# A change to a kernel

A Trainium2 kernel in Tile. Each change is traced through the code before it is run; then its result is given, and at the end why.

## The inputs

From the reference program:

~~~python
D_MODEL = 1024
BATCH = 1
SEQ = 256
DEPTH = 2
N_MIXERS = 4
EPS = 1e-6
Q_BLOCK = 128
CHUNK = 128
MLA_HEADS = 8
MLA_NOPE = 128
MLA_ROPE = 64
MLA_V = 128
MLA_Q_LORA = 384
MLA_KV_LORA = 256
ROPE_THETA = 10000.0
DIFF_HEADS = 8
DIFF_HD = D_MODEL // (2 * DIFF_HEADS)
MLSTM_HEADS = 8
MLSTM_QK = D_MODEL // 2 // MLSTM_HEADS
MLSTM_V = D_MODEL // MLSTM_HEADS
RET_HEADS = D_MODEL // 256
RET_QK = 256
RET_V = 2 * D_MODEL // RET_HEADS
FFN_HIDDEN = 2816
CONV_W = 3
DEPTH_2 = 1
HEAD_DIM = 64
MOBA_HEADS = 8
MOBA_BLOCK = 256
MOBA_TOPK = 3
DSA_HEADS = 8
DSA_MAX_TOPK = 256
IDX_HEADS = 8
IDX_DIM = 64
N_GROUPS = 4
EXPERTS_PER_GROUP = 8
N_EXPERTS = N_GROUPS * EXPERTS_PER_GROUP
EXPERT_TOPK = 2
EXPERT_FF = 512
DISPATCH_BLOCK = 256
Q_CHUNK = 128
RMS_EPS = 1e-6
NEG = -1e30
MOBA_WIDTH = MOBA_HEADS * HEAD_DIM
DSA_WIDTH = DSA_HEADS * HEAD_DIM
IDX_SCALE = (IDX_HEADS * IDX_DIM) ** -0.5
IN_COLS = sum(IN_SIZES)
SPLIT_POINTS = tuple(int(v) for v in np.cumsum(IN_SIZES)[:-1])
def setup_inputs(seed=0):
    out = dict(first_inputs(seed))
    for name, value in second_inputs(seed + 1).items():
        if name != "x":
            out[name + "_2"] = value
    return out
def setup_inputs(seed=0):
    import zlib
    import numpy as np
    out = dict(_drawn_inputs(seed))
    spreads = {}
    factors = {'ffn_conv_b': 3.262,
     'diff_subln_g': 3.859,
     'g_mix_2': 4.96,
     'g_ffn_2': 4.033,
     'b_group_2': 8.0,
     'b_expert_2': 8.0,
     'g_final_2': 2.836}
    for name, (base, spread) in spreads.items():
        noise = np.random.default_rng([zlib.crc32(name.encode()), seed]).standard_normal(out[name].shape)
        drawn = base * np.exp(spread * noise) if base else spread * noise
        out[name] = __import__('jax').numpy.asarray(drawn.astype(out[name].dtype))
    for name, factor in factors.items():
        out[name] = (out[name] * factor).astype(out[name].dtype)
    return out
~~~

## The kernel

This version passes the check below. Parts that the changes do not touch are left out, as marked.

~~~python
import itertools
import math
from contextlib import ExitStack, contextmanager
import numpy as np
import concourse.bass as bass
import concourse.tile as tile
from concourse import mybir
from concourse._compat import with_exitstack
FT = mybir.dt.float32
FR = mybir.dt.float32r
BF = mybir.dt.bfloat16
I32 = mybir.dt.int32
# ... lines 13 to 19 left out
T = 256
# ... lines 21 to 47 left out
class Net:
# ... lines 49 to 55 left out
        self.wp = pool("wp")
# ... lines 57 to 65 left out
    def ps(self, shape=(512,)):
        return self.t(self.pp, (512,), FT, "ps", 8)
    def acc(self):
        return [self.ps() for _ in range(2)]
    def small(self, n, tag=None, dt=FT, bufs=None):
# ... lines 71 to 73 left out
    def wload(self, src, shape):
# ... lines 75 to 77 left out
        t = self.t(self.wp, (n,), FT, "w", self.NW)
# ... lines 79 to 85 left out
    def pair(self, n, pool=None, tag="w", bufs=None):
        return [self.t(pool or self.sw, (n,), FR, tag + z, bufs or self.NS) for z in "hl"]
    def wsplit(self, raw, n, *where, eng=None, later=False):
        hi, lo = self.pair(n, *where)
# ... lines 90 to 96 left out
        self.nc.scalar.activation(v(hi), raw, AF.Copy)
        low = lambda: (eng or self.nc.vector).tensor_sub(v(lo), raw, v(hi).bitcast(FT))
        if later:
            return (hi, lo), low
        low()
        return hi, lo
    def mm3(self, out, a, b, start, stop):
        mm = self.nc.tensor.matmul
        mm(out, a[0], b[0], start=start, stop=False)
        mm(out, a[0], b[1], start=False, stop=False)
        mm(out, a[1], b[0], start=False, stop=stop)
    def bcast(self, pool, src, n=D, tag="gb"):
        t = self.t(pool, (n,), FT, tag, 1)
# ... lines 110 to 160 left out
    def settled(self):
        with ExitStack() as s:
            for x in self.after:
                s.enter_context(self.tc.issue_after(x))
            yield
    def evac(self, ps, hi, lo):
        a = self.nc.scalar.activation(hi, ps, AF.Copy)
        d = self.nc.vector.tensor_sub(lo, ps, hi.bitcast(FT))
        return a.ins, d.ins
    def transposed(self, y, n, hi, lo, b):
        for k0 in range(0, n, 4):
# ... lines 172 to 177 left out
            x = self.evac(pv, sl(hi), sl(lo))
# ... lines 179 to 181 left out
    def gain(self, src, eng=None):
        self.gp = self.t(self.dp, (D,), FT, "gain", 1)
# ... lines 184 to 186 left out
    def gained(self, b, eng):
        w = [self.t(self.np, (512,), FT, f"nu{n}", 2) for n in range(2)]
        for n in range(2):
            if eng[n]:
                sl = slice(n * 512, (n + 1) * 512)
# ... lines 192 to 195 left out
    def diag(self, r):
        dg = self.t(self.np, (128,), FT, "dg", 2)
# ... lines 198 to 204 left out
    def spun(self, w, r):
        self.nc.vector.tensor_scalar(w[0], w[0], r, None, op0=OP.mult)
        self.nc.scalar.activation(w[1], w[1], AF.Copy, scale=r)
# ... lines 208 to 211 left out
    def hi(self, q, xT, b, i):
        return self.nc.scalar.activation(xT[0][:, 4 * i:4 * i + 4, b * 128:(b + 1) * 128], q[i], AF.Copy)
    def lo(self, q, xT, b, i):
        sl = lambda x: x[:, 4 * i:4 * i + 4, b * 128:(b + 1) * 128]
        return self.nc.vector.tensor_sub(sl(xT[1]), q[i], sl(xT[0]).bitcast(FT))
    def both(self, q, xT, b):
        for i in range(2):
            a, d = self.hi(q, xT, b, i), self.lo(q, xT, b, i)
        self.after = [x.ins for x in (self.pool_ins, a, d)]
    def first(self, gnext):
        nc = self.nc
        xT = self.xt()
        with self.phase("np") as self.np, self.ordered():
# ... lines 225 to 227 left out
            for b in range(2):
                for i, p in enumerate(self.halves(self.h[:, b])):
                    self.square(p, s[b], i)
                self.rstd_begin(s[b])
                dg.append(self.diag(self.rstd_end(s[b])))
                w.append(self.gained(b, ((nc.gpsimd, nc.gpsimd), (nc.vector, nc.vector))[b]))
# ... lines 234 to 238 left out
    def finish(self, accs, g, gnext, work, steady=True):
        nc, v, h = self.nc, self.nc.vector, self.h
        sl = [slice(0, 512), slice(512, 1024)]
# ... lines 242 to 247 left out
        with self.ordered():
            sa, sh, u = [[self.small(8) for _ in range(2)] for _ in range(2)] + [[[None, None], [None, None]]]
            def mul(b, n):
                u[b][n] = self.t(self.np, (512,), FT, f"nu{n}", 2)
# ... lines 252 to 277 left out
            for i in range(2):
                self.hi(q0, xT, 0, i)
# ... lines 280 to 283 left out
            for i in range(2):
                self.lo(q0, xT, 0, i)
# ... lines 286 to 293 left out
            for i in range(2):
                a = self.hi(q1, xT, 1, i)
                early(xT, 1, i, 0)
                d = self.lo(q1, xT, 1, i)
                early(xT, 1, i, 1)
            self.after = [x.ins for x in (self.pool_ins, a, d)]
# ... lines 300 to 309 left out
    def out_mm(self, ks, bs=(0, 1), ns=(0, 1)):
# ... lines 311 to 314 left out
        for b in bs:
            for n in ns:
                for k in ks:
                    a = [x[:, k, b * 128:(b + 1) * 128] for x in aT]
                    self.mm3(accs[b][n], a, [x[:, n * 512:(n + 1) * 512] for x in pieces[k]], k == 0, k == 7)
# ... lines 320 to 342 left out
    def setup(self):
        nc = self.nc
        self.tiles, self.head, self.begun = [], None, None
        self.eps = self.small(1, "eps", bufs=1)
        nc.gpsimd.memset(self.eps, EPS)
        keep = lambda shape, tag, dt=FT: self.t(self.cp, shape, dt, tag, 1)
# ... lines 349 to 351 left out
        self.h = self.t(self.hp, (2, D), FT, "h", 1)
# ... lines 353 to 355 left out
        c = self.t(self.cp, (C_PM,), FT, "consts", 1)
        nc.sync.dma_start(c, self.ins["consts"][:, :C_PM])
        nc.sync.dma_start(self.h[:, 1], xv[:, 1])
        self.dense = self.t(self.dp, (C_N - C_COS,), FT, "dense", 1)
# ... lines 360 to 365 left out
    def pipe(n, *stages, drain=()):
        state = {}
        for t in range(n + len(stages) - 1):
            if 0 <= t - n < len(drain):
                drain[t - n]()
            for lag, stage in enumerate(stages):
                if 0 <= t - lag < n:
                    state[t - lag] = stage(t - lag, state.get(t - lag))
    def late_consts(self):
        raw = self.t(self.lp, (2, 128), FT, "raw", 1)
        for t, at, n in ((raw.rearrange("p a b -> p (a b)"), C_TRI, 256), (self.dense, C_COS, C_N - C_COS)):
            self.nc.sync.dma_start(t, self.ins["consts"][:, at:at + n])
        self.nc.gpsimd.tensor_copy(self.ranks, raw)
    def A(self, shape, tag, dt=FT, bufs=1):
        return self.t(self.ap, shape, dt, tag, bufs)
    def zeroed(self, tag):
        z = self.A((T,), "rw", bufs=2)
        out = [self.pair(T, self.ap, f"{tag}{j}", 1) for j in range(2)]
        self.nc.gpsimd.memset(z, 0.0)
        for j in range(2):
            r = slice(64 * (1 - j), 64 * (1 - j) + 64)
# ... lines 387 to 389 left out
    def rope_split(self, ps, out):
        v = self.nc.vector
        u = self.A((T,), "ru")
        def put(w):
            v.tensor_add(u, u, w)
            for j, (hi, lo) in enumerate(out):
                r = slice(64 * j, 64 * j + 64) if len(out) > 1 else slice(0, 128)
                self.nc.scalar.activation(hi[r], u[r], AF.Copy)
                v.tensor_sub(lo[r], u[r], hi[r].bitcast(FT))
        return self.rope_from(ps, u, True, put)
    def rope_from(self, ps, out, later=False, put=None):
        nc = self.nc
        u = out
        w = self.A((T,), "rw", bufs=2)
        nc.scalar.activation(u, ps, AF.Copy)
        for q in range(4):
            a, b = 32 * q, 32 * (q ^ 1)
            nc.scalar.activation(w[a:a + 32], ps[b:b + 32], AF.Copy)
        nc.gpsimd.tensor_mul(u, u, self.cos)
        nc.gpsimd.tensor_mul(w, w, self.sin)
        if put:
            return lambda: put(w)
# ... lines 412 to 414 left out
    def mla_begin(self):
        nc = self.nc
        w = lambda n: self.ins[n][0]
        t = [self.t(self.wp, (4096,), FT, "w", self.NW) for _ in range(2)]
# ... lines 419 to 427 left out
    def mla_split(self, j, *where):
        out = []
        for i, n in ((0, 768), (1, 640)):
            raw = self.lat_w[i][:, j * n:(j + 1) * n]
            hi, lo = where[i] if len(where) > i else self.pair(n)
            self.nc.scalar.activation(hi, raw, AF.Copy)
            self.nc.vector.tensor_sub(lo, raw, hi.bitcast(FT))
            out.append((hi, lo))
        self.lat[j] = out
    def mla(self, xT):
        nc, ins, A = self.nc, self.ins, self.A
        w = lambda n: ins[n][0]
        tu, tq = self.mla_w
        gq, gk = self.gl
        for g in self.gl:
            nc.gpsimd.tensor_scalar(g, g, -0.5, None, op0=OP.mult)
        with self.phase("mla") as self.ap:
            cq = [A((3, T), f"cq{i}", FR) for i in range(2)]
            ck = [A((2, T), f"ck{i}", FR) for i in range(2)]
            kr = self.zeroed("kr")
            accs = [self.acc() for _ in range(2)]
            def latent(b, ks, parts=(0, 1)):
                for k in ks:
                    a = [x[:, k, b * 128:(b + 1) * 128] for x in xT]
                    for i in parts:
                        n = (384, 320)[i]
                        self.mm3(accs[b][i][:, :n], a, [x[:, k % 2 * n:(k % 2 + 1) * n] for x in self.lat[k // 2][i]], k == 0, k == 7)
            for j in range(2):
                if j:
                    self.mla_split(j)
                for b in range(2):
                    latent(b, (2 * j, 2 * j + 1))
            big = [A((2048,), t, FR).rearrange("p (z n) -> p z n", z=2) for t in ("kn", "v")]
            part = lambda x, n: [x[:, z, :n] for z in range(2)]
            self.mla_split(2, part(A((2048,), "vl", FR).rearrange("p (z n) -> p z n", z=2), 768))
            self.mla_split(3, part(big[0], 768), part(big[1], 640))
            kvp = {}
            def kv_split(q, k):
                kvp[q, k], low = self.wsplit(tu[:, k * 2048 + q * 1024:k * 2048 + (q + 1) * 1024], 1024, later=True)
                return low
            kv_split(0, 0)()
            kv_low = kv_split(0, 1)
            pkr = self.ps()
            ys = A((2048,), "knl").rearrange("p (b n) -> p b n", b=2)
            yr = [A((T,), "qrh", bufs=2) for _ in range(2)]
            yq = [A((2 * T,), "P", bufs=2) for _ in range(2)]
            class Norm:
                def __init__(n, i):
                    n.i, n.w, n.g = i, (384, 256)[i], (gq, gk)[i]
                    n.y = [ys[:, b, :n.w] if i else yq[b][:, :n.w] for b in range(2)]
                    n.p = [accs[b][i][:, :n.w] for b in range(2)]
                    n.s = self.small(2)
                def square(n, b):
                    nc.scalar.activation(n.y[b], n.p[b], AF.Square, accum_out=n.s[:, b:b + 1], scale=math.sqrt(384 / n.w))
                def root(n):
                    v = nc.vector
                    x, r, n.y1, t = [self.small(2) for _ in range(4)]
                    nc.scalar.activation(r, n.s, AF.Sqrt, scale=1.0 / 384.0, bias=self.eps)
                    v.tensor_scalar(x, n.s, 1.0 / 384.0, EPS, op0=OP.mult, op1=OP.add)
                    v.reciprocal(n.y1, r)
                    v.tensor_mul(t, n.y1, n.y1)
                    v.tensor_mul(t, t, x)
                    v.scalar_tensor_tensor(n.y1, t, -3.0, n.y1, op0=OP.add, op1=OP.mult)
                    for b in range(2):
                        v.scalar_tensor_tensor(n.y[b], n.p[b], n.y1[:, b:b + 1], n.g, op0=OP.mult, op1=OP.mult)
            def rope_rows(b):
                z = yr[b].rearrange("p (w z c d) -> p w z c d", w=2, z=2, c=2)
                src = accs[b][1][:, 256:320].rearrange("p (c d) -> p c d", c=2)
                for j in range(2):
                    nc.scalar.activation(z[:, 0, j], src, AF.Copy)
                    for c in range(2):
                        nc.scalar.activation(z[:, 1, j, c], src[:, 1 - c], AF.Copy)
            def turned_kv(b):
                r = self.transposed(ys[:, b, :256], 2, ck[0], ck[1], b)
                for w in range(2):
                    nc.tensor.transpose(pkr[:, w * T + b * 128:w * T + (b + 1) * 128], yr[b][:, w * 128:(w + 1) * 128], self.ident)
                return r
            def turned_q(b):
                return self.transposed(yq[b], 3, cq[0], cq[1], b)
            def value(q, b):
                p = self.ps()
                for k in range(2):
                    wv = [x.rearrange("p (h c) -> p h c", h=4)[:, :, 128:] for x in kvp[q, k]]
                    self.mm3(p.rearrange("p (h c) -> p h c", h=4), [x[:, k, b * 128:(b + 1) * 128] for x in ck], wv, k == 0, k == 1)
                return p
            def key(q, hh):
                p = self.ps()
                for k in range(2):
                    self.mm3(p[:, :T], [x[:, hh * 256:hh * 256 + 128] for x in kvp[q, k]], [x[:, k, :] for x in ck], k == 0, k == 1)
                self.evac(p[:, :T], *[x[:, 4 * q + hh] for x in kn])
            def value_out(q, b):
                self.evac(value(q, b), *[x[:, b, q * 512:(q + 1) * 512] for x in v])
            for b in range(2):
# ... lines 521 to 539 stand in the diff
                nkv.square(1)
                nkv.root()
                kv_low()
                for b in range(2):
                    rope_rows(b)
                latent(0, range(4, 8), (0,))
# ... lines 546 to 552 stand in the diff
                first, lows = zip(*rope_weights(0, 0, True))
                kn = [x.rearrange("p (h t) -> p h t", h=8) for x in self.split_tiles(2048, "kn")]
                v = [x.rearrange("p (b d) -> p b d", b=2) for x in self.split_tiles(2048, "v")]
                value_out(0, 0)
                for hh in range(3):
                    key(0, hh)
                turned_q(0)
# ... lines 560 to 591 stand in the diff
                sc = self.ps().rearrange("p (b k) -> p b k", b=2)
                for b in range(2):
                    bs = slice(b * 128, (b + 1) * 128)
                    self.mm3(sc[:, b], [x[:, bs] for x in qn], [x[:, hd] for x in kn], True, False)
                    self.mm3(sc[:, b], [x[:, bs] for x in qr], kr[hd % 2], False, True)
                mx = self.small(2)
                nc.vector.reduce_max(mx, sc, axis=AX.X)
                nc.vector.tensor_scalar(mx, mx, -scale, None, op0=OP.mult)
                pb = A((2, T), "P", bufs=2)
                sm = self.small(2)
                for b in range(2):
                    nc.scalar.activation(pb[:, b], sc[:, b], AF.Exp, scale=scale, bias=mx[:, b:b + 1], accum_out=sm[:, b:b + 1])
                rc = self.small(2)
                self.positive = sm[:, 0:1]
                nc.vector.reciprocal(rc, sm)
                for b in range(2):
                    nc.vector.tensor_scalar(pb[:, b], pb[:, b], rc[:, b:b + 1], None, op0=OP.mult)
                if hd == 0:
                    value_out(1, 0)
                    for hh in range(4):
                        key(1, hh)
                    value_out(1, 1)
                return [pb[:, b] for b in range(2)]
            def values(hd, pT):
                po = self.ps()[:, :T]
                for kb in range(2):
                    self.mm3(po, [x[:, kb, hd * 128:(hd + 1) * 128] for x in v], [x[:, kb] for x in pT], kb == 0, kb == 1)
                self.evac(po, oT[0][:, hd], oT[1][:, hd])
            step = lambda k: lambda: self.out_step(k)
            self.out_begin(oT, w("mla_w_o"))
            self.pipe(8, project, scores, lambda hd, pb: self.att_T(pb, True), values, drain=(step(0), step(1), step(2)))
        return self.proj_out(self.to_ffn(ins["norm_g"][0, 1], ins["norm_g"][1, 0]))
    def split_tiles(self, n, tag, bufs=1):
        return [self.A((n,), tag + x, FR, bufs) for x in ("", "l")]
    def att_T(self, pr, split=False):
        pt = self.ps().rearrange("p (k q) -> p k q", k=2)
        for b in range(2):
            for kb in range(2):
                self.nc.tensor.transpose(pt[:, kb, b * 128:(b + 1) * 128], pr[b][:, kb * 128:(kb + 1) * 128], self.ident)
        if split:
            pT = self.pair(2 * T, self.ap, "PT", 2)
            self.evac(pt.rearrange("p k q -> p (k q)"), *pT)
            return [x.rearrange("p (k q) -> p k q", k=2) for x in pT]
        pT = self.A((2, T), "PT", bufs=2)
        self.nc.scalar.activation(pT, pt, AF.Copy)
        return pT
    def bproj(self, out, w, xT, sl=slice(0, T), ks=range(8)):
        for k in ks:
            self.mm3(out[:, sl], [x[:, k * 128:(k + 1) * 128] for x in w], [x[:, k, sl] for x in xT], k == 0, k == 7)
    def aproj_part(self, p, pc, xT, b, ks):
        for k in ks:
            a = [x[:, k, b * 128:(b + 1) * 128] for x in xT]
            self.mm3(p[b], a, [x[:, (k % 2) * 512:(k % 2 + 1) * 512] for x in pc[k // 2]], k == 0, k == 7)
    def aproj_head(self, t, n=3):
        with self.settled():
            pc = [self.wsplit(t[0][:, j * 1024:(j + 1) * 1024], 1024) for j in range(n)]
        def early(xT, b, i, lo):
            self.begun = self.begun or (self.acc(), pc)
            for k in range(4 * i, min(4 * i + 4, 2 * n)):
                for j in range(2 - lo):
                    w = pc[k // 2][j][:, (k % 2) * 512:(k % 2 + 1) * 512]
                    self.nc.tensor.matmul(self.begun[0][b], xT[lo][:, k, b * 128:(b + 1) * 128], w, start=k + j + lo == 0, stop=False)
        return [t], early
    def aproj(self, tw, xT, out):
        split = lambda j: self.wsplit(tw[:, j * 1024:(j + 1) * 1024], 1024)
        if self.begun:
            p, pc = self.begun
            self.begun = None
        else:
            p, pc = self.acc(), []
        for j in range(len(pc), 4):
            with self.settled():
                pc.append(split(j))
            for b in range(2):
                self.aproj_part(p, pc, xT, b, (2 * j, 2 * j + 1))
        for b in range(2):
            self.nc.vector.tensor_copy(out(b), p[b])
    def chunk(self, tw, n, c):
        return self.wsplit(tw[:, :8 * n].rearrange("p (k n) -> p k n", k=8)[:, :, c * 128:(c + 1) * 128], 1024)
    def diff_head(self):
# ... lines 672 to 678 left out
        nc, ins, A = self.nc, self.ins, self.A
# ... lines 680 to 685 left out
    def diff_heads(self, xT, wq, scale, lag):
        nc, ins, A = self.nc, self.ins, self.A
        with self.phase("diff") as self.ap:
# ... lines 689 to 703 left out
            oT, cur = [], {}
            def project(hd, _):
                q, hh = hd // 4, hd % 4
                if hh == 0:
                    cur["k"] = self.wload(wq[:, :, 1024 + q * 512:1024 + (q + 1) * 512], (8, 512))[0]
                    cur["q"] = self.wload(wq[:, :, q * 512:(q + 1) * 512], (8, 512))[0]
                p = self.ps()[:, :T]
                self.bproj(p, self.chunk(cur["k"], 512, hh), xT)
                kp = A((T,), "kp", bufs=KB)
                nc.scalar.activation(kp, p, AF.Copy)
                p = self.ps()[:, :T]
                self.bproj(p, self.chunk(cur["q"], 512, hh), xT)
                qq = A((T,), "dq", bufs=KB)
                nc.scalar.activation(qq, p, AF.Copy)
                bias = A((2, T), "bias", bufs=2)
                with self.settled():
                    nc.gpsimd.tensor_scalar(bias, self.const(C_DIST, 512).rearrange("p (b k) -> p b k", b=2), -(2.0 ** -(hd + 1)) / scale, None, op0=OP.mult)
                return qq, kp, bias
            def weigh(hd, st):
# ... lines 723 to 725 left out
                for b in range(2):
                    for j in range(2):
                        r = slice(64 * j, 64 * j + 64)
                        nc.tensor.matmul(sc2[j][:, b], qq[r, b * 128:(b + 1) * 128], kp[r], start=True, stop=True)
                for b in range(2):
# ... lines 731 to 738 left out
                    pa.append((s, sm, rc))
# ... lines 740 to 748 left out
            group = {hd: (g, n) for g, n in ((0, 3), (3, 3), (6, 2)) for hd in range(g, g + n)}
            def values(hd, pT):
                g, n = group[hd]
                if hd == g:
                    cur[g] = A((2, n, 128), f"o{n}"), self.small(8)
                o, s8 = cur[g]
                po = self.ps()[:, :T].rearrange("p (b d) -> p b d", b=2)
                for b in range(2):
                    for kb in range(2):
                        nc.tensor.matmul(po[:, b], pT[:, kb, b * 128:(b + 1) * 128], v[:, kb, hd * 128:(hd + 1) * 128], start=kb == 0, stop=kb == 1)
                nc.scalar.activation(o[:, :, hd - g], po, AF.Copy)
                for b in range(2):
                    j = self.t(self.dp, (512,), BF, "junk", 1)
                    i = b * n + hd - g
                    nc.scalar.activation(j[:, :128], o[:, b, hd - g], AF.Square, accum_out=s8[:, i:i + 1])
            def normed(g):
                o, s8 = cur[g]
# ... lines 766 to 769 left out
            def put(p, at):
                hi, lo = [at(x) for x in oT]
                a = nc.scalar.activation(hi, p, AF.Copy, scale=sg)
                d = nc.vector.scalar_tensor_tensor(lo, p, sg, hi.bitcast(FT), op0=OP.mult, op1=OP.subtract)
                return a.ins, d.ins
            def turn(g):
                if g == 0:
                    oT[:] = self.xt()
                o, n = cur[g][0], group[g][1]
                for b in range(2):
# ... lines 780 to 782 left out
                    self.after = put(p[:, :n * 128].rearrange("p (h t) -> p h t", h=n), lambda x: x[:, g:g + n, b * 128:(b + 1) * 128])
# ... lines 784 to 823 left out
    def group_scores(self, q, k):
        mm = self.nc.tensor.matmul
        scs = [self.ps() for _ in range(4)]
        for b in range(2):
            for f in range(2):
                for h in range(4):
                    r = slice(32 * h, 32 * h + 32)
                    mm(scs[h][:, 128 * b:128 + 256 * b], q[f][r, b * 128:(b + 1) * 128], k[f][r, :128 * (b + 1)], start=f == 0, stop=f == 1)
        return scs
    def masked_softmax(self, scs, mask, last):
        nc, A = self.nc, self.A
        scale = 0.125
        seg = (slice(0, 128), slice(128, 384))
        mx, sm, rc = self.small(4), self.small(4), self.small(4)
        ss = []
        for j in range(2):
# ... lines 840 to 843 left out
            ss.append(s)
# ... lines 845 to 850 left out
        for j in range(2):
            for b in range(2):
# ... lines 853 to 856 left out
                else:
                    nc.scalar.activation(x, x, AF.Copy, scale=rc[:, i:i + 1])
        return ss
    def masked_T(self, ss):
        out = []
        for s in ss:
# ... lines 863 to 866 left out
            self.nc.scalar.activation(pT, pt[:, :384], AF.Copy)
            out.append(pT)
        return out
    def masked_values(self, pTs, v, pr, oT):
        po = self.ps()
        for j in range(2):
            cs = slice((2 * pr + j) * 64, (2 * pr + j + 1) * 64)
            r = slice(64 * j, 64 * j + 64)
            self.nc.tensor.matmul(po[r, 0:256], v[:, 0, cs], pTs[j][:, 0:256], start=True, stop=False)
            self.nc.tensor.matmul(po[r, 128:256], v[:, 1, cs], pTs[j][:, 256:384], start=False, stop=True)
        self.evac(po[:, :T], oT[0][:, pr], oT[1][:, pr])
    def hyb(self, xT):
        with ExitStack() as heads:
            op = heads.enter_context(self.phase("heads", side="right"))
# ... lines 881 to 884 left out
            with self.phase("mix") as mp:
# ... lines 886 to 888 left out
                heads.close()
# ... lines 890 to 893 left out
    def rope_halves(self, u):
        g = self.nc.gpsimd
        w = [self.A((T,), "rw", bufs=4) for _ in range(2)]
# ... lines 897 to 904 left out
    def hyb_heads(self, xT, oTs):
        nc, A, load = self.nc, self.A, self.hyb_load
        wi = self.ins["w_in_2"][0].rearrange("(k p) n -> p k n", p=128)
        with self.phase("hatt") as self.ap:
            for a in (0, 64):
                nc.gpsimd.tensor_scalar(self.sin[a:a + 32], self.sin[a:a + 32], -1.0, None, op0=OP.mult)
            def chunk(tw, g, f, u):
                p = self.ps()[:, :T]
                self.bproj(p, self.half_chunk(tw, g, f), xT)
                nc.scalar.activation(u, p, AF.Copy)
            vs, tws, qi = [], [], []
            kps = [A((T,), f"hk{i}") for i in range(4)]
            def value_proj(c):
                v = A((2, 512), "hv", bufs=2)
                self.aproj(load(c, 512), xT, lambda b: v[:, b])
                vs.append(v)
            value_proj(1024)
            tw = load(3072, 512)
            for g in range(2):
# ... lines 924 to 927 left out
                qi.append(u)
            tw = self.wload(wi[:, :, 3584:3656], (8, 72))[1]
            hi, lo = self.pair(1024)
            cols = lambda x: x.rearrange("p (k n) -> p k n", k=8)
            for a, b, c, d in ((0, 72, 0, 72), (72, 128, 8, 64)):
                nc.scalar.activation(cols(hi)[:, :, a:b], tw[:, :, c:d], AF.Copy)
                nc.vector.tensor_sub(cols(lo)[:, :, a:b], tw[:, :, c:d], cols(hi)[:, :, a:b].bitcast(FT))
            p = self.ps()[:, :T]
            self.bproj(p, (hi, lo), xT)
            wiT = A((T,), "wiT")
            nc.scalar.activation(wiT[64:72], p[64:72], AF.Copy, scale=IDX_SCALE)
            ki = [A((T,), f"ki{f}") for f in range(2)]
            for f in range(2):
                for h in range(4):
                    nc.scalar.activation(ki[f][32 * h:32 * h + 32], p[32 * f:32 * f + 32], AF.Copy)
            self.rope_halves(ki)
            wiv = A((2, 8), "wiv")
            def index_weights():
# ... lines 946 to 948 left out
                nc.scalar.activation(wiv.rearrange("p b h -> p (b h)"), p[:, :16], AF.Copy)
# ... lines 950 to 952 left out
            seg = (slice(0, 128), slice(128, 384))
            def index(b):
                nk = 128 * (b + 1)
                pj = [self.ps() for _ in range(4)]
                for g in range(2):
                    for f in range(2):
                        for h in range(4):
                            r = slice(32 * h, 32 * h + 32)
# ... lines 961 to 984 left out
            def first(b):
                index(b)
                weighted(b, 0)
            aside = {(0, 1): [index_weights], (1, 1): [lambda: first(0)], (2, 0): [lambda: weighted(0, 1)],
                     (2, 1): [lambda: first(1)], (3, 0): [lambda: weighted(1, 1)]}
            points = [(i, f) for i in range(3, 7) for f in range(2)]
            for b in range(2):
                for r in range(9):
                    n = len(points) - b
                    aside.setdefault(points[b + r * n // 9], []).append(lambda b=b, r=r: select(b, r))
            def project(i):
                g, isq = divmod(i, 2)
                z = g // 2
                cq, ck, cv = ((0, 512, 1024), (1536, 2048, 2560))[z]
                if i % 4 == 0:
                    if z:
                        value_proj(cv)
                    tws.append((load(ck, 512), load(cq, 512)))
# ... lines 1003 to 1010 left out
            def gate(m, z):
                if (m, z) == (0, 0):
                    self.gates_load(0)
                if z == 0:
                    self.pg.append(self.ps().rearrange("p (z t) -> p z t", z=2))
# ... lines 1016 to 1031 left out
    def gates_load(self, half):
        nc, w = self.nc, lambda n: self.ins[n + "_2"][0]
        self.tg = [self.hyb_load(3656 + z * 1024 + half * 512, 512) for z in range(2)]
        tpp = self.t(self.wp, (4096,), FT, "w", self.NW)
        self.tp = [tpp[:, z * 2048:(z + 1) * 2048] for z in range(2)]
        for z, n in enumerate(("w_proj_a", "w_proj_b")):
            nc.sync.dma_start(self.tp[z].rearrange("p (k n) -> p k n", k=4), w(n)[:, half * 512:(half + 1) * 512].rearrange("(k p) n -> p k n", p=128))
    def hyb_gates(self, xT, oTs, mixT):
        nc, A = self.nc, self.A
        with self.phase("hout") as self.ap:
            for half in range(2):
# ... lines 1043 to 1046 left out
                for z in range(2):
                    for m in todo:
                        if z == 0:
                            self.pg.append(self.ps().rearrange("p (z t) -> p z t", z=2))
                        self.bproj(self.pg[m][:, z], self.chunk(tg[z], 512, m), xT)
                for m in range(4):
# ... lines 1053 to 1058 left out
                    for z in range(2):
                        pc = self.wsplit(tp[z].rearrange("p (k n) -> p k n", k=4)[:, :, m * 128:(m + 1) * 128], 512)
                        for k in range(4):
                            self.mm3(pp[:, z], [x[:, k * 128:(k + 1) * 128] for x in pc], [x[:, k, :] for x in oTs[z]], k == 0, k == 3)
                    nc.vector.tensor_mul(sg, sg, pp)
                    nc.gpsimd.tensor_add(sg[:, 0], sg[:, 0], sg[:, 1])
                    self.evac(sg[:, 0], mixT[0][:, half * 4 + m], mixT[1][:, half * 4 + m])
    def router_load(self, pool):
        nc = self.nc
        w = lambda n: self.ins[n + "_2"][0]
        wr, br = self.router = self.t(pool, (8, 36), FT, "wr", 1), self.t(pool, (36,), FT, "br", 1)
        with nc.allow_non_contiguous_dma(reason="router weights"):
            nc.sync.dma_start(wr[:, :, 0:4], w("w_group").rearrange("(k p) n -> p k n", p=128))
            nc.sync.dma_start(wr[:, :, 4:36], w("w_expert").rearrange("(k p) n -> p k n", p=128))
# ... lines 1073 to 1075 left out
    def to_moe(self):
        nc, v, h = self.nc, self.nc.vector, self.h
        N = lambda shape, tag, dt=FT, bufs=1: self.t(self.np, shape, dt, tag, bufs)
        w = lambda n: self.ins[n + "_2"][0]
        ys = [N((D,), f"y{b}") for b in (1, 0)][::-1]
        wr, br = self.router
# ... lines 1082 to 1104 left out
        def go(accs, work):
# ... lines 1106 to 1111 left out
            def turned(b, n):
# ... lines 1113 to 1116 left out
                nc.scalar.activation(yT[b, n], p.rearrange("p (k t) -> p k t", k=4), AF.Copy)
            def logits(b, n):
                for k in range(4):
                    nc.tensor.matmul(lp[:, b * 36:(b + 1) * 36], yT[b, n][:, k], wr[:, 4 * n + k], start=(n, k) == (0, 0), stop=(n, k) == (1, 3))
            ss = [self.small(8) for _ in range(2)]
            def half(b, n):
                sl = slice(n * 512, (n + 1) * 512)
# ... lines 1124 to 1132 left out
            def scaled(b):
                rs.append(self.rstd_end(ss[b], True))
# ... lines 1135 to 1137 left out
            def high(b, n):
                yk, hi, _ = part(b, n)
                nc.scalar.activation(hi, yk, AF.Copy)
            def low(b, n, eng):
                yk, hi, lo = part(b, n)
                eng.tensor_sub(lo, yk, hi.bitcast(FT))
# ... lines 1144 to 1148 left out
            with self.in_order():
# ... lines 1150 to 1155 left out
                low(0, 0, v)
# ... lines 1157 to 1162 left out
                low(0, 1, nc.gpsimd)
# ... lines 1164 to 1170 left out
                low(1, 0, nc.gpsimd)
# ... lines 1172 to 1183 left out
                low(1, 1, v)
# ... lines 1185 to 1212 left out
    def spill(self, key):
        v = self.nc.vector
        for r in range(2):
            v.tensor_scalar(key[:, r], self.rp[:, 64:96], 64.5 + 128 * r, None, op0=OP.is_gt)
        kv = key.rearrange("p r e -> p (r e)")
# ... lines 1218 to 1228 left out
    def wtile(self):
        where = SLOTS[self.wi % len(SLOTS)]
        self.wi += 1
        pool, tag, bufs = {"e": (self.mw0, "mw", 2), "w": (self.wp, "w", self.NW)}.get(where) or (self.mwa[int(where)], "mw", 1)
        return self.t(pool, (4096,), FT, tag, bufs)
# ... lines 1234 to 1252 left out
    def product(self, h3, hid, r, cs=slice(0, 4)):
# ... lines 1254 to 1259 left out
    def row_scales(self, dg):
# ... lines 1261 to 1266 left out
        self.rb = self.t(self.ex, (T,), FT, "rb", 1)
        self.nc.scalar.activation(self.rb, p, AF.Copy)
    def turn(self, hid, hT, pt, cs=(0, 4)):
# ... lines 1270 to 1272 left out
        self.nc.scalar.activation(hT[:, a:b].rearrange("p c s -> p (c s)"), pt[:, a * 128:b * 128], AF.Copy)
# ... lines 1274 to 1276 left out
    def fetch(self, n):
        for _ in range(n):
            self.ahead.append(self.wslot(*self.order.pop(0)))
# ... lines 1280 to 1289 left out
    def pairs(self, ps):
        nc, v, io, accs = self.nc, self.nc.vector, self.io, self.accs
        mm = nc.tensor.matmul
        A = lambda shape, tag, dt=FT, bufs=1: self.t(self.ep, shape, dt, tag, bufs)
# ... lines 1294 to 1302 left out
        def gated(g, oh):
            og = A((2, 4, 64), "og")
            for b in range(2):
                nc.gpsimd.tensor_mul(og[:, b], oh[:, b].bitcast(FT), spread(self.gate, b, g))
            return og
        def gather(oh, xg, k0):
# ... lines 1309 to 1315 left out
            nc.scalar.activation(xg[:, k0:k0 + 2], p, AF.Copy)
# ... lines 1317 to 1327 left out
        def slots(q, og):
# ... lines 1329 to 1331 left out
            GT, gs, r = self.t(self.ex, (T,), FR, "GT", 2), self.small(1, "gs", bufs=2), self.t(self.ex, (1,), FT, "rg", 2)
# ... lines 1333 to 1336 left out
        def down(hT, wt, n, gs, last):
# ... lines 1338 to 1343 left out
            nc.scalar.activation(ys[0][n], p, AF.Copy, scale=gs)
            v.scalar_tensor_tensor(ys[1][n], p, gs, ys[0][n].bitcast(FT), op0=OP.mult, op1=OP.subtract)
# ... lines 1346 to 1349 left out
        before, now = None, None
# ... lines 1351 to 1355 left out
        for p in ps:
# ... lines 1357 to 1370 left out
            if p == 15:
# ... lines 1372 to 1375 left out
                halves = slice(0, 2), slice(2, 4)
# ... lines 1377 to 1402 left out
    def overflow(self):
        nc, tc = self.nc, self.tc
        n = nc.values_load(self.ni[0:1, 0:1], min_val=0, max_val=7)
        A = lambda shape, tag, dt=FT, bufs=1: self.t(self.ep, shape, dt, tag, bufs)
        own = A((2, 4, 64), "oh", FR), A((2, 4, 64), "og"), A((8, 256), "xg"), A((4, 128), "hid"), A((4, 128), "hT")
        wt, ps = [self.wtile() for _ in range(3)], [self.ps() for _ in range(4)]
# ... lines 1409 to 1411 left out
    def overflowing(self, wt, ps, oh, og, xg, hid, hT):
# ... lines 1413 to 1428 left out
        for b in range(2):
            v.tensor_scalar(ohv[:, b], io, rs[:, b:b + 1], None, op0=OP.is_equal)
            v.tensor_scalar(ogv[:, b], ohv[:, b].bitcast(FT), gs[:, b:b + 1], None, op0=OP.mult)
# ... lines 1432 to 1462 left out
    def final_gain(self):
# ... lines 1464 to 1470 left out
        for n in range(2):
            p = self.ps()
            nc.tensor.matmul(p, one, g[:, n * 512:(n + 1) * 512], start=True, stop=True)
            nc.scalar.activation(self.gp[:, n * 512:(n + 1) * 512], p, AF.Copy)
    def final(self, accs):
# ... lines 1476 to 1483 left out
        def scaled(b, r):
            nc.scalar.activation(y[:, b, 0], y[:, b, 0], AF.Copy, scale=r)
# ... lines 1486 to 1500 left out
    def moe_all(self):
        with ExitStack() as more:
            open_ = lambda name: more.enter_context(self.phase(name))
            first, self.ep = open_("moe0"), open_("moe")
            self.mwa = [first] + [open_(f"moe{i}") for i in range(1, 4)]
# ... lines 1506 to 1514 left out
    def ffn(self, i, xT, gnext):
        nc, ins, A = self.nc, self.ins, self.A
        wd = ins["ffn_w_down"][i].rearrange("(m p) n -> p m n", p=128)
        accs = [self.acc() for _ in range(2)]
        with self.phase("ffn") as self.ap, self.phase("ffnn") as self.np:
# ... lines 1520 to 1525 left out
            def down(m, b, hT, pd, ns=(0, 1)):
                for n in ns:
                    self.mm3(accs[b][n], [x[:, b * 128:(b + 1) * 128] for x in hT], [x[:, n * 512:(n + 1) * 512] for x in pd], m == 0, m == 21)
# ... lines 1529 to 1540 left out
            for m0 in range(0, 22, 4):
# ... lines 1542 to 1547 left out
                for mm in range(ng):
# ... lines 1549 to 1571 left out
                    self.evac(ge, hT[0], hT[1])
                    last.append((m, hT, td[:, mm * D:(mm + 1) * D]))
# ... lines 1574 to 1586 left out
def kernel_body(ctx, tc, ins, out, stop=None):
# ... lines 1588 to 1591 left out
    with net.phase("hp", side="right") as net.hp, net.phase("dp", side="right") as net.dp, net.phase("sw", side="right") as net.sw:
# ... lines 1593 to 1596 left out
        x = net.first(gn[0, 2])
# ... lines 1598 to 1630 left out
~~~

## The check

Each version is built for the chip and then run in the instruction-level simulator with its race detector on. The run must end, and the outputs must be finite and agree with the reference within bounds. A version can fail by a data race, a semaphore race, a deadlock, NaN or inf, wrong values, a read of memory that it has not written, or a refusal by the build. The simulator fills memory that was never written with NaN and refuses most reads of bytes that still belong to an earlier tile. Tile gives a tile its slot at its first write; tiles of one tag take their slots in the order in which the code first writes them, while other ready work may be reordered; a deadlock over slots is found when the kernel is built.

## Change 1, to the kernel above

~~~diff
--- before.py
+++ after.py
@@ -521,19 +521,35 @@
                 latent(b, range(4, 8), (1,))
             def rope_keys():
                 v = nc.vector
-                u, w = A((T,), "ru"), A((T,), "rw", bufs=2)
+                z = A((2 * T,), "PTh", bufs=2)
+                u, w = z[:, :T], z[:, T:]
                 v.tensor_mul(u, pkr[:, :T], self.cos)
                 v.tensor_mul(w, pkr[:, T:], self.sin)
                 v.tensor_add(u, u, w)
-                for j, (hi, lo) in enumerate(kr):
-                    r = slice(64 * j, 64 * j + 64)
-                    nc.scalar.activation(hi[r], u[r], AF.Copy)
-                    v.tensor_sub(lo[r], u[r], hi[r].bitcast(FT))
+                def put():
+                    for j, (hi, lo) in enumerate(kr):
+                        r = slice(64 * j, 64 * j + 64)
+                        nc.scalar.activation(hi[r], u[r], AF.Copy)
+                        v.tensor_sub(lo[r], u[r], hi[r].bitcast(FT))
+                return put
             cur = {}
             def rope_weights(q, pr, later=False):
                 tv = tq[q][:, :2304].rearrange("p (k h c) -> p k h c", k=3, h=4)
                 return [self.wsplit(tv[:, :, 2 * pr:2 * pr + 2, c], *where, later=later) for c, where in
                         ((slice(128, 192), (384, self.ap, "r", 1)), (slice(0, 128), (768,)))]
+            def query_rope(wr):
+                qr = self.pair(T, self.ap, "qr", 2)
+                p = self.ps()[:, :T]
+                for k in range(3):
+                    self.mm3(p, [x[:, k * 128:(k + 1) * 128] for x in wr], [x[:, k, :] for x in cq], k == 0, k == 2)
+                return qr, self.rope_split(p, [qr])
+            def query(hd):
+                p = self.ps()[:, :T]
+                for k in range(3):
+                    self.mm3(p, [x[:, k * 256 + hd % 2 * 128:k * 256 + (hd % 2 + 1) * 128] for x in cur["nope"]], [x[:, k, :] for x in cq], k == 0, k == 2)
+                qn = self.pair(T, self.ap, "qn", 2)
+                self.after = self.evac(p, *qn)
+                return qn
             nkv, nq = Norm(1), Norm(0)
             with self.ordered():
                 nkv.square(0)
@@ -546,7 +562,7 @@
                 latent(1, range(4, 7), (0,))
                 nq.square(0)
                 turned_kv(0)
-                self.after = turned_kv(1)
+                turned_kv(1)
                 latent(1, (7,), (0,))
                 nq.square(1)
                 nq.root()
@@ -560,32 +576,31 @@
                 turned_q(1)
                 for low in lows:
                     low()
-                rope_keys()
+                key(0, 3)
+                value_out(0, 1)
+                put_keys = rope_keys()
+                qr, rope = query_rope(first[0])
+                put_keys()
+                cur["nope"] = first[1]
+                heads = [(query(0), qr)]
+                low = kv_split(1, 0)
+                rope()
+                low()
+                heads.append((query(1), qr))
+                kv_split(1, 1)()
                 self.table(AF.Exp)
-            key(0, 3)
-            value_out(0, 1)
             scale = 192 ** -0.5
             oT = self.xt()
             def project(hd, _):
-                q, pr, jj = hd // 4, hd // 2 % 2, hd % 2
-                if jj == 0:
+                if hd < 2:
+                    return heads[hd]
+                rope = lambda: None
+                if hd % 2 == 0:
                     with self.settled():
-                        wr, cur["nope"] = rope_weights(q, pr) if hd else first
-                    qr = self.pair(T, self.ap, "qr", 2)
-                    p = self.ps()[:, :T]
-                    for k in range(3):
-                        self.mm3(p, [x[:, k * 128:(k + 1) * 128] for x in wr], [x[:, k, :] for x in cq], k == 0, k == 2)
-                    cur["qr"] = qr
-                    rope = self.rope_split(p, [qr])
-                p = self.ps()[:, :T]
-                for k in range(3):
-                    self.mm3(p, [x[:, k * 256 + jj * 128:k * 256 + (jj + 1) * 128] for x in cur["nope"]], [x[:, k, :] for x in cq], k == 0, k == 2)
-                qn = self.pair(T, self.ap, "qn", 2)
-                self.evac(p, *qn)
-                if jj == 0:
-                    rope()
-                if hd < 2:
-                    kv_split(1, hd)()
+                        wr, cur["nope"] = rope_weights(hd // 4, hd // 2 % 2)
+                    cur["qr"], rope = query_rope(wr)
+                qn = query(hd)
+                rope()
                 return qn, cur["qr"]
             def scores(hd, st):
                 qn, qr = st
~~~

### Trace

1. The hunks in order.
 - `rope_keys`: scratch moves from tags `ru`/`rw` to one `A((2 * T,), "PTh", bufs=2)`, halved into u and w. The writes to `kr` move into a returned `put`.
 - New helpers `query_rope` (tags `qr`, `ps`, `ru`, `rw`) and `query` (tags `qn`, `ps`). `query` sets `self.after`.
 - `self.after = turned_kv(1)` loses its assignment.
 - `key(0, 3)` and `value_out(0, 1)` move inside `ordered()`, ahead of `rope_keys`. The projections of heads 0 and 1, `kv_split(1, 0)` and `kv_split(1, 1)` also move inside.
 - `project` returns `heads[hd]` for hd < 2 and uses the helpers afterwards.

2. Scratch size and tag. `self.pair(2 * T, self.ap, "PT", 2)` forms tags `PTh` and `PTl`, each FR, 512 elements, 2048 bytes, 2 slots. The new z is 512 FT elements, also 2048 bytes, with the same bufs. The tag does not grow. `ru` and `rw` stay in use in `rope_split`, so the pool's total is unchanged.

3. Does z hold a slot too long? It is first written by `v.tensor_mul(u, pkr[:, :T], self.cos)` and last read by `v.tensor_sub(lo[r], u[r], ...)` in `put_keys()`. The first `att_T` comes at pipe trip t = 2, after the ordered block. It takes the second slot, and the next takes z's slot, whose last reader is already earlier in the program. No cycle. Both halves are written before `v.tensor_add(u, u, w)`.

4. Operand legality in `rope_keys`. Each `tensor_mul` has one PSUM input (`pkr`) and one SBUF input, within the one-PSUM-input limit the Trainium skill gives for VectorE. The add takes two SBUF inputs starting at partition 0. In `put`, j = 1 uses partitions 64 to 127 for `hi`, `u` and `lo` alike, so both SBUF inputs start in the same quadrant. The two f32r outputs are still produced by the same copy and subtraction.

5. Is `kr` complete before a read? `zeroed("kr")` fills one half of each of its tiles at the start, and `put_keys()` writes the other halves after the query-rope matmuls. Its first reader is `self.mm3(sc[:, b], ..., kr[hd % 2], ...)` in `scores(0)` at t = 1, later in the code. Tile derives that dependency from the tile accesses.

6. PSUM slots, tag `ps`, 8. `accs` takes 4 banks, `pkr` one. The last readers of `accs` are `rope_rows` and the two `root` calls. By `key(0, 3)` those are all behind, leaving `pkr` plus short-lived tiles. `key(0, 3)` and `value_out(0, 1)` each write one bank and evacuate it at once. `pkr` is freed by the second multiply of `rope_keys`. `query_rope` takes one bank, read by the ACT copies in `rope_from` before it returns. `query(0)` and `query(1)` take one each, read by `evac`. No reader of a bank stands behind the write that would need that bank, even if the block pins each engine to program order.

7. `key(0, 3)` and `value_out(0, 1)` inputs: `kvp[0, 0]` and `kvp[0, 1]`, with `kv_low()` already called, and `ck` for both b after `turned_kv(1)`. `kn` and `v` are bound a few lines above. The local `v` in `rope_keys` is separate, so `value_out` still sees the tile list.

8. `query_rope(first[0])`. `first, lows = zip(...)` puts the rope pair (384) at index 0 and the nope pair (768) at 1. Both lows have been called. `cq` is complete after `turned_q(1)`. Slices k * 128 for k = 0..2 cover 384. `cur["nope"] = first[1]` precedes `query(0)`. Its slices are 0:128, 256:384, 512:640 for head 0 and 128:256, 384:512, 640:768 for head 1, inside 768.

9. Tag `qrh`: `yr` holds both of its slots, then `qr` needs one. The last readers of `yr` are the transposes into `pkr` in `turned_kv`. The first write of `qr` is in `rope()`, well after. Tag `qrl` has no earlier tile. The returned `qr` is unwritten when `heads = [(query(0), qr)]` is built, but that only stores handles; `rope()` runs two lines later, before any score matmul.

10. `ru` (1 slot) and `rw` (2 slots). `rope_keys` no longer touches them. `query_rope` writes u and w by ACT, multiplies on GpSimd in SBUF, and `rope()` adds and splits. The next `ru` write is in `project(2)`, after `rope()`. Would interleaving `put_keys()` between them disturb u? No: its u is in z, under `PTh`. With the old `ru` tag, one slot would have had to serve both live tiles; the new tag removes that cycle.

11. Weight pairs `wh`/`wl`, `NS` slots, value not printed. First-write order before: kv(0,0), kv(0,1), nope(0), kv(1,0), kv(1,1), nope(2). After: the same. The passing order already needs three live: kv(0,0), kv(0,1), nope(0). When kv(1,0) is written, both kv(0,*) pairs have had their last readers in `key(0, 3)` and `value_out(0, 1)`, which now stand earlier. So three slots suffice: kv(1,0) and kv(1,1) take the two freed ones, and nope(2) follows nope(0), whose last reader is `query(1)`. The deferred `low()` of kv(1,0) comes before the one of kv(1,1), so `wl` keeps its order. Closed without knowing `NS`.

12. kv(1,*) data. `kv_split(1, 0)` reads `tu[:, 1024:2048]` and `kv_split(1, 1)` reads `tu[:, 3072:4096]`, the same ranges as before, in a 4096-element tile. Their readers are in `scores(0)`, after both lows.

13. `qn`, 2 slots. heads[0] and heads[1] fill them. The third is in `project(2)` at t = 2, and `scores(0)` was traced at t = 1. Trip t = 5: `project(5)` needs the slot of head 3, read by `scores(3)` at t = 4. Last, t = 7: `project(7)` reuses head 5's, read at t = 6. `qr`: `project(4)` needs the slot of heads 0 and 1, read by `scores(1)` at t = 2; `project(6)` needs that of heads 2 and 3, read at t = 4. No cycle.

14. `project` values. hd = 2: q = 0, pr = 1, as the old formula gives. hd = 4: (1, 0). hd = 6: (1, 1). Odd hd keeps `cur["qr"]` and `rope` is a no-op. `cur["qr"]` is never read before hd = 2, since heads 0 and 1 return stored pairs. The single-slot `rh`/`rl` pair is rewritten in `project(2)`, after its matmuls in `query_rope`.

15. `self.after`. `evac` returns `a.ins, d.ins`, an iterable of instructions as `settled` expects. In `project(2)` the weight split is queued behind the evacuation of `query(1)`; in `project(4)`, behind `query(3)`. Each target precedes its follower in the code, and needs nothing the follower produces. No backward edge. The dropped assignment leaves no `settled()` use in the printed code before `query(0)` sets a new value.

16. `self.table(AF.Exp)` stays at the block's end. Between the Sqrt uses and it only copies were added on ACT, and the Trainium skill says copy is in every table set. The bodies of `ordered` and `table` are left out.

17. Weighing: the arithmetic is unchanged and each reused tag frees its slot before the next write. The riskiest new access is z in the slots of `PTh`, closed by `put_keys()` standing before any `att_T`; next is kv(1,*) inside the pinned block, closed by `value_out(0, 1)` standing before `kv_split(1, 0)`. No fault was found. The forecast is a pass, with some doubt left for the unprinted ordering helper.

Verdict before the run: it passes the check (chance of passing: 87 in 100).

### Result

The version passed the check. It also gave the right result on a Trainium2 chip.

## Why change 1 passed

A near version deadlocked:

~~~text
DeadlockException: Deadlock detected!
Tile ru_111_514 (needed by I-516, InstActivation from kernel.py::404) is waiting for a slot of tag 'ru' of pool 'mla' (bufs=1); all of that tag's slots are held by ru_106_497.
Tile w_273_1235 (needed by I-1236, InstDMACopy from kernel.py::84) is waiting for a slot of tag 'w' of pool 'wp' (bufs=5); all of that tag's slots are held by w_126_571, w_127_573, w_18_114, w_20_120, w_21_122.
If the tiles on a line above must be live at the same time, raise bufs= for their tag or give some of them another tag.
  line 1641, in kernel: with _tile.TileContext(nc) as tc:
~~~

From that version to this one:

~~~diff
--- before.py
+++ after.py
@@ -522,5 +522,6 @@
             def rope_keys():
                 v = nc.vector
-                u, w = A((T,), "ru"), A((T,), "rw", bufs=2)
+                z = A((2 * T,), "PTh", bufs=2)
+                u, w = z[:, :T], z[:, T:]
                 v.tensor_mul(u, pkr[:, :T], self.cos)
                 v.tensor_mul(w, pkr[:, T:], self.sin)
~~~

The easiest place to break is the order `put_keys = rope_keys()`, `qr, rope = query_rope(first[0])`, `put_keys()`. The keys' `u` is written in `rope_keys`, but its last readers are the copies and subtractions inside `put`. Between them `query_rope` reaches `rope_from`, where `nc.scalar.activation(u, ps, AF.Copy)` first writes a tile of tag `ru`, one slot.

In the near version the keys' `u` also had tag `ru`. The message says so: `ru_111_514`, needed by I-516, an activation, waits for the only slot, held by `ru_106_497`. The first is the query's `u`, the second the keys'. The holder's readers are written after the waiting instruction, in the same `with self.ordered():` block. Its body is left out; if it holds each engine to code order, as its name suggests, the copies in `put` cannot run ahead of the waiting activation and the slot never comes free. The second line, tag `w` with five slots, is likely work queued behind this block; the message does not name that link.

The line that keeps this version right is `z = A((2 * T,), "PTh", bufs=2)`. It takes a slot of a tag whose next user, `att_T`, comes after `put_keys()`. In the kernel before the change, `rope_keys` finished its reads of `u` before returning, so one `ru` slot was enough.

The deciding rule is that a slot is taken at first write, in code order within a tag, and freed only after the last use. It comes from the stated check and the message.

The trace in hindsight. The forecast was right. Step 10 decided it: it saw that `put_keys()` runs while the query's `ru` tile is live and that the old tag would have made one slot serve both tiles, exactly the near version's message. Step 3 closed the other half, the reuse of the `PTh` slots by `att_T`. The result settles the doubt over the left-out ordering helper (steps 6, 16), the slot demand that step 11 closed without the printed `NS`, and the dropped `self.after` of step 15 for this version. Step 11's unchanged order also leaned on the left-out body of `out_begin`.

To carry over. When a change postpones the last reads of a scratch tile past another helper, list the tags that helper writes first; a shared single-slot tag then deadlocks where the pinned code order holds the postponed reads behind the helper's first write, and there a borrowed tag with no other slot free is safe only if its next user comes after those reads.
